# A change to a kernel

A Trainium2 kernel in raw Bass. Each change is traced through the code before it is run; then its result is given, and at the end why.

## The inputs

From the reference program:

~~~python
D_MODEL = 1024
BATCH = 1
SEQ = 256
DEPTH = 1
N_HEADS = 8
HEAD_DIM = 64
ATTN_WIDTH = N_HEADS * HEAD_DIM
ROPE_THETA = 10000.0
MOBA_BLOCK = 256
MOBA_TOPK = 3
Q_CHUNK = 64
SSM_GROUP_SIZE = 16
SSM_GROUPS = 32
SSM_WIDTH = SSM_GROUPS * SSM_GROUP_SIZE
SSM_STATE = 64
DT_MIN = 0.001
DT_MAX = 0.1
IN_WIDTH = SSM_WIDTH + 3 * ATTN_WIDTH + 2 * D_MODEL
N_EXPERTS = 32
TOP_K = 4
D_FF = D_MODEL
SWIGLU_ALPHA = 1.702
SWIGLU_LIMIT = 7.0
MOE_BLOCK = 128
NORM_EPS = 1e-6
NEG_INF = -1e30
DEPTH_2 = 4
N_MIXERS = 3
N_CONV_LAYERS = (DEPTH_2 + 2) // 3
N_POOL_LAYERS = (DEPTH_2 + 1) // 3
N_ATTN_LAYERS = DEPTH_2 // 3
CONV_WIDTH = 3
POOL_WINDOWS = (2, 4, 8, 16)
N_POOL_GROUPS = len(POOL_WINDOWS)
POOL_GROUP_CH = D_MODEL // N_POOL_GROUPS
HEAD_DIM_2 = 128
N_HEADS_2 = D_MODEL // (2 * HEAD_DIM_2)
Q_BLOCK = 128
NUM_BUCKETS = 32
MAX_DISTANCE = 128
D_FF_2 = ((8 * D_MODEL // 3 + 255) // 256) * 256
EPS = 1e-6
_drawn_inputs = setup_inputs
def setup_inputs(seed=0):
    out = dict(first_inputs(seed))
    for name, value in second_inputs(seed + 1).items():
        if name != "x":
            out[name + "_2"] = value
    return out
def setup_inputs(seed=0):
    import zlib
    import numpy as np
    out = dict(_drawn_inputs(seed))
    spreads = {}
    factors = {'ssm_lam_re': 8.0, 'b_gate': 8.0, 'b_up': 8.0, 'b_down': 8.0, 'lambda_k1_2': 8.0}
    for name, (base, spread) in spreads.items():
        noise = np.random.default_rng([zlib.crc32(name.encode()), seed]).standard_normal(out[name].shape)
        drawn = base * np.exp(spread * noise) if base else spread * noise
        out[name] = jnp.asarray(drawn.astype(out[name].dtype))
    for name, factor in factors.items():
        out[name] = (out[name] * factor).astype(out[name].dtype)
    return out
~~~

## The kernel

This version passes the check below. Parts that the changes do not touch are left out, as marked.

~~~python
from contextlib import ExitStack
import numpy as np
import concourse.bass as bass
from concourse import mybir
ALU = mybir.AluOpType
ACT = mybir.ActivationFunctionType
AX_X = mybir.AxisListType.X
F32 = mybir.dt.float32
F32R = mybir.dt.float32r
I32 = mybir.dt.int32
P = 128
T = 256
TT = T // P
D = 1024
KC = D // P
SSM_W = 512
SC = SSM_W // P
GROUPS, STATE, GCH = 32, 64, 16
ST = GROUPS * STATE // P
HEADS, HD = 8, 64
E, TOPK, F = 32, 4, 1024
CAP = 64
HALF = 512
EXTRA = T * TOPK // CAP
BLOCKS = E + EXTRA + 1
PASSES = -(-T // CAP)
LIMIT, ALPHA = 7.0, 1.702
# ... lines 28 to 33 left out
HEADS2, HD2 = 4, 128
# ... lines 35 to 39 left out
PIECE = 16 * P
SLOTS = 12
PRE_SLOTS = 8
RAW = 6
AHEAD = 4
EARLY = 1
EXPERT_PIECES = 12
FFN_PIECES = 3 * FC2
PI = float(np.pi)
ROUND = 1.5 * 2.0 ** 23
ARENA = 17306
# ... lines 51 to 53 left out
class Columns:
    def __init__(self):
        self.n, self.at = 0, {}
    def add(self, name, width):
        self.at[name] = (self.n, width)
# ... lines 59 to 75 stand in the diff
    for g, w in enumerate(POOL_WINDOWS):
        lo, hi = np.maximum(t - w // 2, 0), np.minimum(t + w - 1 - w // 2, T - 1)
        inside = (t[:, None] >= lo[None, :]) & (t[:, None] <= hi[None, :])
# ... lines 79 to 82 left out
    half, exact = BUCKETS // 2, BUCKETS // 4
# ... lines 84 to 87 left out
def constants():
    out = np.zeros((P, CON.n), np.float32)
    def put(name, value):
        at, w = CON.at[name]
# ... lines 92 to 96 left out
    rotate = np.zeros((P, P))
# ... lines 98 to 103 left out
    half = HD // 2
    freq = np.float32(10000.0) ** (-np.arange(half, dtype=np.float32) / np.float32(half))
    put("inv_freq", np.tile(freq, P // half)[:, None])
    put("eps", np.full((P, 1), EPS))
    put("slot", np.tile(np.arange(CAP), (P, 1)))
# ... lines 109 to 114 left out
class Chain:
    def __init__(self, engine, sem):
        self.engine, self.sem, self.n, self.before = engine, sem, 0, 0
    def __call__(self, instruction):
        self.n += 1
        instruction.then_inc(self.sem, 1)
        self.engine.wait_ge(self.sem, self.before + self.n)
ADA_FIRST = 4
# ... lines 123 to 134 left out
PRE = order_ahead_of_experts()
FRONT_SPLITS = ("y_a", 0, 1, 2, "y_s", 3, 4, "h0", 5, "h1", 6)
N_PRE = len(PRE)
GATES_AT = 2 * ADA_FIRST + 8
ATTN_AT = GATES_AT + HEADS + 2 * ADA_HEADS
# ... lines 140 to 155 stand in the diff
RESULTS = 2 * LAYERS + 1
def result_signals():
    table, n = [[("out_done", i + 1) for i in range(4)]], 4
    for layer in range(LAYERS):
        first, end = LAYER_AT[layer], LAYER_AT[layer] + MIXER_PIECES[layer]
# ... lines 161 to 174 left out
GAIN_ROW = [k + (k > POOL_RESULT) for k in range(RESULTS)]
# ... lines 176 to 184 left out
def late_fills(n):
    return n // RAW + 1
def build(nc, io):
    with ExitStack() as ctx:
        sems = {}
        def sem(name):
            if name not in sems:
                sems[name] = ctx.enter_context(nc.semaphore(name))
            return sems[name]
        def sb(name, shape, dt=F32):
            return ctx.enter_context(nc.sbuf_tensor(name, shape, dt))
# ... lines 196 to 215 stand in the diff
        ada_sum = sb("ada_sum", [P, 4 * P])
        coef = sb("coef", [P, 4, KC])
        etab = sb("etab", [P, BLOCKS], I32)
        basetab = sb("basetab", [P, BLOCKS])
        starts = sb("starts", [P, E], I32)
        nblk = sb("nblk", [P, 2], I32)
        lam2 = sb("lam2", [P, 2])
        lam_e = sb("lam_e", [P, 2])
        lam = sb("lam", [P, 1])
        subln = sb("subln", [P, 2])
        with nc.sbuf_tensor("arena", [P, ARENA], F32) as arena:
# ... lines 227 to 235 stand in the diff
            if len(dims) == 2:
                return v.rearrange("p (a b) -> p a b", b=dims[1])
            if len(dims) == 3:
                return v.rearrange("p (a b c) -> p a b c", b=dims[1], c=dims[2])
            return v
        def view(at, *dims):
            return shaped(arena[:, at:at + int(np.prod(dims))], dims)
        def parts(at, *dims):
            return shaped(arena_parts[:, at:at + int(np.prod(dims))], dims)
# ... lines 245 to 266 left out
        (ssm_dt, ssm_th, ssm_k, ssm_sa, ssm_ca, ssm_sin, ssm_cos, ssm_ar, ssm_r, lb_re, lb_im, f_re, f_im, ssm_den, ssm_a,
         ssm_b, pw_re, pw_im, pw_a, pw_b) = (view(10240 + n * ST, ST) for n in range(20))
        ssm_rad = view(16144, ST)
# ... lines 270 to 287 stand in the diff
        posm = view(16640, TT, E)
        wts = view(16704, TT, E)
# ... lines 290 to 296 left out
        owner = view(17208, BLOCKS)
        ahead = view(17208 + BLOCKS, BLOCKS)
        ended = view(14080, BLOCKS, E)
        ada_parts = (ada_sum[:], diagonal[:].rearrange("p a i -> p (a i)"))
# ... lines 301 to 307 stand in the diff
        sum_sq, part_sq, rstd_ln, rstd_out, x_sq, x_ln, rstd_t = (
            stats[:, a:b] for a, b in ((0, 4), (4, 6), (6, 8), (8, 10), (10, 12), (12, 14), (14, 16)))
        h2 = (shaped(x_parts[:], (KC, T)), parts(4096, KC, T))
# ... lines 311 to 313 left out
        stage = view(12544, 3, 2, T)
# ... lines 315 to 329 left out
        psum = ctx.enter_context(nc.psum_tensor("psum", [P, 8, 512], F32))
        def halves(b, n=1):
            return psum[:, b:b + n, :].rearrange("p a (m t) -> p (a m) t", t=T)
        y_a_parts = (parts(4096, SC, T), parts(5120, SC, T))
        y_s_parts = (parts(3072, SC, T), parts(8192, SC, T))
        h_parts = ((parts(12288, 4, T), parts(13312, 4, T)), (parts(10240, 4, T), parts(11264, 4, T)))
# ... lines 336 to 360 stand in the diff
        late = sem("late_pieces_read")
        def wide(half):
            return slice(HALF * half, HALF * half + HALF)
# ... lines 364 to 366 left out
            return 4 * (c // 4) + 2 * (c % 2) + (c % 4) // 2
        def side(half):
# ... lines 369 to 374 stand in the diff
            sp.dma_start(con[:, 0:CON_HEAD], io["con"][:, 0:CON_HEAD]).then_inc(sem("con_in"), 16)
            sp.dma_start(par[:, 0:PAR_HEAD], io["par"][:, 0:PAR_HEAD]).then_inc(sem("par_in"), 16)
            for n, (name, t) in enumerate(PRE):
                if n >= PRE_SLOTS:
                    sp.wait_ge(pieces, n + 1 - PRE_SLOTS)
                sp.dma_start(ring[:, n % PRE_SLOTS, :], io[name][t]).then_inc(full[n % PRE_SLOTS], 16)
                if n == 1:
                    sp.dma_start(x[:], io["x"][:]).then_inc(sem("x_in"), 16)
                if n == 2 * ADA_FIRST:
                    sp.dma_start(con[:, CON_HEAD:], io["con"][:, CON_HEAD:]).then_inc(sem("rest_in"), 16)
                    sp.dma_start(par[:, PAR_HEAD:], io["par"][:, PAR_HEAD:]).then_inc(sem("rest_in"), 16)
                    sp.dma_start(pos_i[:], io["pos"][:]).then_inc(sem("rest_in"), 16)
            sp.wait_ge(sem("phases_read"), 1)
            last_use = [(i, i % PRE_SLOTS) for i in range(N_PRE - PRE_SLOTS, N_PRE)]
# ... lines 389 to 429 stand in the diff
            for layer in range(LAYERS):
                n = LAYER_AT[layer]
                for t in range(MIXER_PIECES[layer]):
                    load_late(n + t, f"w_mix{layer}", t)
                n, t0 = n + MIXER_PIECES[layer], layer * FFN_PIECES
                for t in range(FFN_HEAD + FFN_BODY):
                    load_late(n + t, "w_ffn", t0 + t)
                with sp.Fori(1, FFN_TRIPS) as i:
                    for t in range(FFN_HEAD, FFN_HEAD + FFN_BODY):
                        sp.wait_ge(late, i * FFN_BODY + (n + t + 1 - RAW))
                        sp.dma_start(ring[:, (n + t) % RAW, :], row("w_ffn", i * FFN_BODY + (t0 + t))
                                     ).then_inc(late_full[(n + t) % RAW], 16)
                for t in range(FFN_PIECES - FFN_TAIL, FFN_PIECES):
                    load_late(n + t, "w_ffn", t0 + t)
            for i, (t, half) in enumerate(REGIONS):
                sp.wait_ge(sem("out_ready"), i + 1)
                cols = slice(4 * half, 4 * half + 4)
                sp.dma_start(io["out"][:, cols, tok(t)], x[:, cols, tok(t)]).then_inc(sem("out_written"), 16)
            sp.wait_ge(sem("out_written"), 4 * 16)
        @block.tensor
        def _(pe):
# ... lines 451 to 473 left out
            def next_slot():
                slot = at["piece"] % PRE_SLOTS
# ... lines 476 to 481 left out
            def conditioning(bank, fill=0):
                for half in range(2):
                    slot = next_slot()
                    for k in range(4):
                        last = mm(psum[32 * k:32 * k + 32, bank, :], cond[:, 4 * half + k:4 * half + k + 1].broadcast_to([P, 32]),
                                  ring[:, slot, k * 512:(k + 1) * 512], start=half == 0, stop=half == 1,
                                  skip_group_check=True, tile_position=(0, 32 * k))
# ... lines 489 to 504 left out
            def pair(src, ready=None):
# ... lines 506 to 510 left out
                slot = next_slot()
# ... lines 512 to 553 left out
            def rotate(n):
# ... lines 555 to 564 left out
            for half in range(2):
                slot = next_slot()
# ... lines 567 to 576 left out
            def attend(head):
# ... lines 578 to 581 left out
                for t, n in ((0, P), (1, 2 * P)):
                    out = psum[:, 7, t * P:t * P + n]
                    mm(out, q_a[rows, c, t * P:(t + 1) * P], k_a[rows, c, 0:n], start=t == 0, stop=False,
                       skip_group_check=True)
                    last = mm(out[:, n - P:n], mask_parts[:, 0:P], mask_parts[:, P:2 * P], start=False, stop=True,
                              skip_group_check=True)
# ... lines 588 to 593 left out
            def attend_out(head):
# ... lines 595 to 603 left out
                mm(out[:, P:2 * P], v_a[:, 1, cols], probs_t[:, 2 * P:3 * P], start=False, stop=True,
                   skip_group_check=True).then_inc(sem("attn_done"), 1)
            def gates_of(head, ahead=()):
                pe.wait_ge(sem("pair_read"), 8 + head)
                slot = next_slot()
# ... lines 609 to 644 left out
            def quad(src, b):
                slot = next_slot()
# ... lines 647 to 742 left out
            def gather():
                for t in range(TT):
                    for half in range(2):
                        last = mm(psum[side(half), 6, :], sel[:, t, :], h_tok[:, t, half * HALF:(half + 1) * HALF],
                                  start=t == 0, stop=t == TT - 1, skip_group_check=True)
                last.then_inc(sem("gathered"), 1)
            def turn_gathered(b):
                pe.wait_ge(sem("g_tok_ready"), b + 1)
# ... lines 751 to 769 stand in the diff
                pe.wait_ge(sem("act_ready"), b + 1)
                for m in range(4):
                    last = turn(psum[:, 5, m * P:(m + 1) * P], act_e[:, m * P:(m + 1) * P], ident)
                last.then_inc(sem("act_turned"), 1)
            def turn_places(b):
                pe.wait_ge(sem("gate_read"), b + 1)
                pe.wait_ge(sem("sel_w_ready"), b + 1)
# ... lines 777 to 792 stand in the diff
                for t in range(TT):
                    for half in range(2):
                        last = mm(psum[:, 2 * t + half, :], sel_t[side(half), tok(t)], y_tok[side(half), :],
                                  start=False, stop=False, skip_group_check=True)
                last.then_inc(sem("scatter_done"), 1)
            def last_scatter(b):
                pe.wait_ge(sem("y_tok_ready"), b)
                for t, half in REGIONS:
                    mm(psum[:, 2 * t + half, :], sel_t[side(half), tok(t)], y_tok[side(half), :],
                       start=False, stop=True, skip_group_check=True).then_inc(sem("out_done"), 1)
# ... lines 803 to 833 left out
            blocks = pe.value_load(nblk[0:1, 0:1], min_val=E, max_val=E + EXTRA)
            final = pe.value_load(nblk[0:1, 1:2], min_val=E - 1, max_val=E + EXTRA - 1)
            with pe.Fori(1, final) as b:
                expert = pe.value_load(etab[0:1, bass.ds(b, 1)], min_val=0, max_val=E - 1)
# ... lines 838 to 850 left out
            pe.wait_ge(sem("hg_ready"), blocks)
            pe.wait_ge(sem("picked_ready"), blocks)
            pe.wait_ge(sem("sel_t_ready"), final)
            pe.wait_ge(sem("act_t_ready"), final)
            hidden(0, E - 1)
            hidden(1, E - 1)
# ... lines 857 to 863 stand in the diff
            at["result"] = at["turned"] = at["spread"] = 0
            def next_input(bank):
# ... lines 866 to 888 left out
            def bank_of_pair(reader):
# ... lines 890 to 892 left out
                pair_readers.append((sem(reader), 1 + sum(r[0] is sem(reader) for r in pair_readers)))
# ... lines 894 to 904 left out
            def late_pair(src, reader, ready=None):
                bank = bank_of_pair(reader)
# ... lines 907 to 1119 left out
        def _(act):
# ... lines 1121 to 1127 left out
                    act.wait_ge(sem("rstd_used"), at["norm"] - 1)
# ... lines 1129 to 1171 left out
                    go(squared, halves(at["pair"] % 2), ACT.Square, scale=scale).then_inc(sem("squares_ready"), 1)
                go(dst, halves(at["pair"] % 2), fn, scale=scale).then_inc(sem("pair_read"), 1)
# ... lines 1174 to 1192 left out
            def softmax_exp(head):
# ... lines 1194 to 1196 left out
                for t, m in ((0, P), (1, 2 * P)):
                    last = go(probs[:, t * P:t * P + m], psum[:, 7, t * P:t * P + m], ACT.Exp, bias=sng[:, t:t + 1],
                              scale=HD ** -0.5, accum_out=ssum[:, t:t + 1])
# ... lines 1200 to 1206 left out
            def columns_out(head):
                if head >= 0:
                    act.wait_ge(sem("ada_summed"), ADA_FIRST + head + 1)
                    at_ = 4 * (ADA_FIRST + head)
# ... lines 1211 to 1260 left out
            for i in range(4):
                pair_out(mixed[:, 2 * i:2 * i + 2, :], n, scale=1.0 / 8, squared=squares[:, 2 * i:2 * i + 2, :])
                n += 1
                if i == 1:
                    act.wait_ge(sem("bias_in"), 4 * 16)
                    for at_ in (E, 3 * E):
                        go(high[at_:at_ + E], bias_raw[at_:at_ + E], ACT.Copy).then_inc(sem("bias_split"), 1)
                    for at_ in (0, 2 * E):
                        go(bias[at_:at_ + E], bias_raw[at_:at_ + E], ACT.Copy).then_inc(sem("bias_split"), 1)
                if i == 2:
                    act.wait_ge(sem("line_read"), 2)
                    act.dma_start(line_dram.ap()[:, 0:2 * T - 1], line[:, 0:2 * T - 1]).then_inc(sem("line_out"), 16)
# ... lines 1273 to 1278 left out
            go(strips, psum[:, 2, 0:T], ACT.Copy).then_inc(sem("strips_read"), 1)
            def x_turned_out(t):
                act.wait_ge(sem("tokens_turned"), 2 * t + 1)
                for half in range(2):
                    go(x_t[:, t, wide(half)], psum[:, half, :], ACT.Copy).then_inc(sem("tokens_ready"), 1)
            x_turned_out(0)
            act.dma_start(b_down[0:E, :], io["bias"][0:E, 2 * F:3 * F]).then_inc(sem("b_down_in"), 16)
            act.wait_ge(sem("top_ready"), 1)
            for t in range(TT):
                last = go(wts[:, t, :], lg[:, t, :], ACT.Exp, bias=nv1[:, t:t + 1])
            last.then_inc(sem("route_exp"), 1)
# ... lines 1290 to 1296 stand in the diff
                act.wait_ge(sem("gathered"), b + 1)
                go(g_tok, psum[:, 6, :], ACT.Copy).then_inc(sem("g_tok_ready"), 1)
            def turned_out(b):
                act.wait_ge(sem("g_turned"), b + 1)
                go(hg, psum[:, 6, :].rearrange("p (m h c) -> p m h c", h=2, c=CAP), ACT.Copy).then_inc(sem("hg_ready"), 1)
# ... lines 1302 to 1305 left out
            go(wts_t[0:E, :], psum[0:E, 2, 0:T], ACT.Copy).then_inc(sem("wts_t_ready"), 1)
            def load_gain(row):
                if row >= RESULTS + 1:
                    return
                act.dma_start(gains[:, (row + 1) % 2, :], bass.AP(gain_dram, gain_block(row) * D, [[0, P], [1, D]])
                              ).then_inc(sem(f"gain_in{row % 2}"), 16)
# ... lines 1312 to 1315 left out
            act.dma_start(gain_dram.ap()[0:rows, :], gains_t[:, 0:P]).then_inc(sem("gain_out"), 16)
            for i in range(2):
                act.dma_start(gain_dram.ap()[rows + i * KC:rows + (i + 1) * KC, :], gains_t[0:KC, (i + 1) * P:(i + 2) * P]
                              ).then_inc(sem("gain_out"), 16)
            act.wait_ge(sem("tables"), 2)
# ... lines 1321 to 1327 stand in the diff
                   ).then_inc(sem("act_t_ready"), 1)
            def expert_result(b):
                act.wait_ge(pieces, b * EXPERT_PIECES + (N_PRE + EXPERT_PIECES))
                act.wait_ge(sem("scatter_done"), b + 1)
                go(y_tok, psum[:, 7, :], ACT.Copy).then_inc(sem("y_tok_ready"), 1)
            final = act.value_load(nblk[0:1, 1:2], min_val=E - 1, max_val=E + EXTRA - 1)
# ... lines 1334 to 1339 left out
            g2 = pa("norm_g2", 4 * LAYERS, KC)
            def late_first(n, i=None):
# ... lines 1342 to 1353 stand in the diff
            act.wait_ge(sem("gain_out"), 3 * 16)
            expert_gate(final)
            expert_turned(final)
# ... lines 1357 to 1363 left out
            def result_norm(bank, which=range(4)):
# ... lines 1365 to 1367 left out
                for i, (t, half) in enumerate(regions_of(k)):
# ... lines 1369 to 1377 left out
                    else:
                        step(go(rstd_ln[:, t:t + 1], sum_sq[:, 2 * t + 1:2 * t + 2], ACT.Ln, bias=part_sq[:, t:t + 1],
                                scale=1.0 / D))
                        go(rstd_out[:, t:t + 1], rstd_ln[:, t:t + 1], ACT.Exp, scale=-0.5).then_inc(sem("result_rstd"), 1)
# ... lines 1382 to 1384 left out
            def x_rstd():
                at["x_norm"] += 1
                step(go(x_ln, x_sq, ACT.Ln, bias=co("eps"), scale=1.0 / D))
                go(rstd_t, x_ln, ACT.Exp, scale=-0.5).then_inc(sem("x_rstd"), 1)
# ... lines 1389 to 1417 left out
            for layer in range(LAYERS):
# ... lines 1419 to 1453 left out
                else:
# ... lines 1455 to 1461 left out
                    for t in range(TT):
                        for half in range(2):
                            go(v2[:, t, half * 512:(half + 1) * 512], psum[:, 2 * t + half, :], ACT.Copy,
                               scale=rstd_t[:, t:t + 1]).then_inc(sem("v2_read"), 1)
                    def scores_exp(i):
                        act.wait_ge(sem("max2_ready"), i + 1)
                        for s in range(2):
                            last = go(p2[i % 2][:, s, :], halves(SCORE_BANKS[i % 3])[:, s, :], ACT.Exp,
                                      bias=ng2[:, i % 2, s:s + 1], accum_out=sm2[:, i % 2, s:s + 1])
# ... lines 1471 to 1512 left out
                    act.wait_ge(sem("line_out"), 16)
# ... lines 1514 to 1560 left out
        def _(pool):
            pool.wait_ge(sem("bias_split"), 2)
            for at_ in (E, 3 * E):
                nc.gpsimd.tensor_tensor(bias[at_:at_ + E], bias_raw[at_:at_ + E], high[at_:at_ + E], ALU.subtract
# ... lines 1565 to 1588 stand in the diff
            step = Chain(dve, sem("dve_steps"))
            at = {"norm": 0}
            def tt(out, a, b, op):
                return v.tensor_tensor(out, a, b, op)
            def ts(out, a, s1, s2, op0, op1=ALU.bypass):
                return v.tensor_scalar(out, a, s1, s2, op0, op1)
# ... lines 1595 to 1657 left out
            ada_b, first = pa("ada_b"), 4 * ADA_FIRST
# ... lines 1659 to 1668 left out
                        dve.wait_ge(sem("rstd_used"), at["norm"])
# ... lines 1670 to 1675 left out
                        last.then_inc(sem("rstd_used"), 1)
# ... lines 1677 to 1691 left out
                dve.sem_inc(sem("rstd_used"), 1)
# ... lines 1693 to 1748 left out
            v.tensor_copy(mask_parts[:, P:2 * P], co("causal"))
            turned = view(15616, 2, T)
            for n in range(SC):
# ... lines 1752 to 1759 left out
                if n == 1:
                    c_re, c_im = pa("c_re", ST, 32), pa("c_im", ST, 32)
# ... lines 1762 to 1907 left out
            ts(nblk[:, 1:2], end_[:, E - 1:E], -1.0, None, ALU.add).then_inc(sem("tables"), 1)
# ... lines 1909 to 1911 left out
            blocks = dve.value_load(nblk[0:1, 0:1], min_val=E, max_val=E + EXTRA)
# ... lines 1913 to 1919 left out
            def weigh(b, chosen):
                dve.wait_ge(sem("sel_ready"), b + 1)
                for t in range(TT):
                    last = ts(sel_w[:, t, :].rearrange("p (a s) -> p a s", s=CAP), along(sel[:, t, :], 2), wts[:, t, chosen], None,
                              ALU.mult)
                last.then_inc(sem("sel_w_ready"), 1)
            moe = Chain(dve, sem("dve_expert_steps"))
# ... lines 1927 to 1938 stand in the diff
            def expert_places(b):
                dve.wait_ge(sem("places_turned"), b + 1)
# ... lines 1941 to 1946 stand in the diff
                weigh(b, bass.ds(expert_of(b), 1))
                expert_gate(b)
# ... lines 1949 to 1961 left out
            dve.wait_ge(sem("sel_t_ready"), blocks)
            g2 = pa("norm_g2", 4 * LAYERS, KC)
            at["h"] = at["result"] = at["spread"] = 0
            def late_second(n, i=None):
                if n >= N_LATE:
                    return
                dve.wait_ge(late_high, n + 1 if i is None else i * FFN_BODY + (n + 1))
                low_part(v, n).then_inc(late_low, 1)
            def add_result(bank, which=range(4)):
                k = at["result"]
                row = GAIN_ROW[k]
# ... lines 1973 to 2009 left out
            for layer in range(LAYERS):
# ... lines 2011 to 2152 left out
                with dve.Fori(0, FFN_TRIPS) as i:
                    for buf in range(2):
                        late_second(p + AHEAD + 3 * buf, i)
                        gate_pair(i * FFN_BODY + (p + 3 * buf + 1), i * 2 + (it + 3 + buf), buf)
                        late_second(p + AHEAD + 3 * buf + 1, i)
                        up_pair(i * FFN_BODY + (p + 3 * buf + 2), i * 2 + (it + 3 + buf), buf)
                        late_second(p + AHEAD + 3 * buf + 2, i)
                        hidden_second(i * 2 + (it + 3 + buf), buf)
# ... lines 2161 to 2167 stand in the diff
                    tt(raw, raw, scale.unsqueeze(2).broadcast_to([P, KC, 2, P]), ALU.mult).then_inc(sem("pool_scaled"), 1)
                    up_pair(p - FFN_TAIL + 2, it + FC2, 0)
                    late_second(p)
# ... lines 2171 to 2197 left out
def kernel(**inputs):
# ... lines 2199 to 2202 left out
    par = np.zeros((P, PAR.n), np.float32)
    def put(name, value):
        at, w = PAR.at[name]
# ... lines 2206 to 2227 left out
    arrays["bias"] = np.tile(np.concatenate([a[n][0] for n in ("b_gate", "b_up", "b_down")], 1), (2, 1))
# ... lines 2229 to 2246 left out
    w_exp = np.empty((E, EXPERT_PIECES, P, PIECE), np.float32)
    for name, at in (("w_gate", GATE_AT), ("w_up", UP_AT)):
        w = a[name][0].reshape(E, 2, 4, P, 2, HALF).transpose(4, 0, 1, 3, 2, 5).reshape(2, E, 2, P, PIECE)
        for half in range(2):
# ... lines 2251 to 2273 left out
        for n, (which, i) in enumerate(order):
# ... lines 2275 to 2277 left out
    io = {}
    arrays = {n: np.ascontiguousarray(v) for n, v in arrays.items()}
    for name, v in arrays.items():
        io[name] = nc.dram_tensor("in_" + name, v.shape, mybir.dt.from_np(v.dtype), kind="ExternalInput").ap()
    io["out"] = nc.dram_tensor("result", (P, KC, T), F32, kind="ExternalOutput").ap()
# ... lines 2283 to 2285 left out
~~~

## The check

Each version is built for the chip and then run in the instruction-level simulator with its race detector on. The run must end, and the outputs must be finite and agree with the reference within bounds. A version can fail by a data race, a semaphore race, a deadlock, NaN or inf, wrong values, a read of memory that it has not written, or a refusal by the build. The simulator fills memory that was never written with NaN and refuses most reads of bytes that still belong to an earlier tile.

## Change 1, to the kernel above

~~~diff
--- before.py
+++ after.py
@@ -59,17 +59,18 @@
         self.n += width
 PAR = Columns()
 for _name, _w in (("c", KC), ("ada_b", 6 * KC), ("norm_g", 4 * KC), ("lam_re", ST), ("lam_im", ST), ("log_dt", ST),
-                  ("b_re", SC * P), ("b_im", SC * P), ("c_re", ST * 32), ("c_im", ST * 32), ("ssm_d", SC),
-                  ("router_w", KC * E), ("router_b", E),
+                  ("ssm_d", SC), ("router_w", KC * E), ("router_b", E),
                   ("norm_g2", LAYERS * 4 * KC), ("conv_w", 2 * 3 * KC), ("pool_scale", KC), ("lambdas", 4),
-                  ("subln", 2), ("rel_bias", HEADS2)):
+                  ("subln", 2), ("rel_bias", HEADS2), ("par_pad", 2),
+                  ("b_re", SC * P), ("b_im", SC * P), ("c_re", ST * 32), ("c_im", ST * 32)):
     PAR.add(_name, _w)
 CON = Columns()
 for _name, _w in (("ident", P), ("ones", P), ("eps", 1), ("group_sum", 1),
                   ("before", P), ("flip", P), ("slot", CAP), ("block", BLOCKS), ("one_hot", E),
-                  ("rotate", P), ("causal", P), ("bucket", 2 * T - 1), ("inv_freq", 1)):
+                  ("con_pad", 5), ("rotate", P), ("causal", P), ("bucket", 2 * T - 1), ("inv_freq", 1)):
     CON.add(_name, _w)
-PAR_HEAD, CON_HEAD = PAR.at["b_re"][0], CON.at["before"][0]
+PAR_HEAD, CON_HEAD = PAR.at["ssm_d"][0], CON.at["before"][0]
+assert PAR.n % 8 == 0 and CON.n % 8 == 0
 def window_scales():
     t = np.arange(T)
     out = np.zeros((TT, P, len(POOL_WINDOWS), T), np.float32)
@@ -140,16 +141,23 @@
 def gates_at(head):
     return GATES_AT + head + 2 * min(head, ADA_HEADS)
 GATE_AT, UP_AT, DOWN_AT = (0, 4), (2, 6), 8
-STAGED = 8
-PAIR_PIECES = 2 * EXPERT_PIECES
+STAGED = 4
+DOUBLE = 2 * PIECE
+DOUBLES = EXPERT_PIECES // 2
+PAIR_DOUBLES = 2 * DOUBLES
 EXPERT_PAIRS = (E - 2) // 2
-EXPERT_ORDER = (0, 4, 1, 5, 2, 6, 3, 7, 8, 9, 10, 11)
+DOUBLE_ORDER = (0, 2, 1, 3, 4, 5)
+DOUBLE_READ = (4, 4, 8, 8, 10, 12)
+STRAIGHT = 2
+SPLIT_FIRST = (0, 16, 16, 0)
 GATE_DONE, UP_DONE = 4, 8
+def slot_read(slot):
+    return DOUBLE_READ[slot // 2] if slot < 2 * (DOUBLES - STRAIGHT) else slot + 1
 MIXER_PIECES = (16, 1, 16, 16)
 FFN_HEAD, FFN_BODY, FFN_TRIPS, FFN_TAIL = 5, 6, (FC2 - 3) // 2, 4
 LAYER_AT = [sum(MIXER_PIECES[:i]) + i * FFN_PIECES for i in range(LAYERS)]
 N_LATE = sum(MIXER_PIECES) + LAYERS * FFN_PIECES
-assert EXPERT_PIECES == SLOTS and FFN_BODY == RAW and PAIR_PIECES % STAGED == 0 and E == 2 * EXPERT_PAIRS + 2 and FFN_HEAD + FFN_BODY * FFN_TRIPS == FFN_PIECES - FFN_TAIL
+assert EXPERT_PIECES == SLOTS and FFN_BODY == RAW and PAIR_DOUBLES % STAGED == 0 and DOUBLES - STRAIGHT == STAGED and E == 2 * EXPERT_PAIRS + 2 and FFN_HEAD + FFN_BODY * FFN_TRIPS == FFN_PIECES - FFN_TAIL
 MIXER_H, FFN_H = (0, 0, 3, 5), (1, 2, 4, 6)
 REGIONS = ((0, 0), (0, 1), (1, 0), (1, 1))
 BY_HALF = ((0, 0), (1, 0), (0, 1), (1, 1))
@@ -196,20 +204,27 @@
         with nc.sbuf_tensor("ring", [P, SLOTS, PIECE], F32) as ring:
             pass
         ring_parts = sb("ring_parts", [P, SLOTS, PIECE], F32R)
+        with nc.sbuf_tensor("xh_rows", [P, DOUBLE], F32) as xh_rows:
+            pass
         with nc.sbuf_tensor("x", [P, KC, T], F32) as x:
             pass
         x_parts = sb("x_parts", [P, KC * T], F32R)
         h = sb("h", [P, KC, T])
+        with nc.sbuf_tensor("par_rows", [P, PAR.n + PIECE], F32) as par_rows:
+            pass
         par = sb("par", [P, PAR.n])
-        con = sb("con", [P, CON.n])
-        with nc.sbuf_tensor("front_rows", [P, PIECE], F32) as front_rows:
-            pass
         pos_i = sb("pos_i", [P, T], I32)
         diagonal = sb("diagonal", [P, 4, P])
         rstd = sb("rstd", [P, T])
         rstd_x = sb("rstd_x", [P, T])
         lnv = sb("lnv", [P, T])
         line = sb("line", [HEADS2, 2 * T])
+        with nc.sbuf_tensor("con_parts", [P, CON.n + 2 * P], F32R) as con_parts:
+            pass
+        con = sb("con", [P, CON.n])
+        with nc.sbuf_tensor("mask_rows", [P, 2 * P], F32) as mask_rows:
+            pass
+        mask_parts = sb("mask_parts", [P, 2 * P], F32R)
         ada = sb("ada", [P, 6, KC])
         cond_e = sb("cond_e", [P, KC])
         cond = sb("cond", [P, KC])
@@ -227,9 +242,6 @@
             pass
         arena_parts = sb("arena_parts", [P, ARENA], F32R)
         stats = sb("stats", [P, 16])
-        with nc.sbuf_tensor("mask_rows", [P, 2 * P], F32) as mask_rows:
-            pass
-        mask_parts = sb("mask_parts", [P, 2 * P], F32R)
         line_dram = nc.dram_tensor("line_scratch", [HEADS2, 2 * T], F32, kind="Internal")
         gain_dram = nc.dram_tensor("gain_scratch", [(4 * LAYERS + 2) * KC, P], F32, kind="Internal")
         def shaped(v, dims):
@@ -270,18 +282,27 @@
         ph_re = ring[:, 8:10, :].rearrange("p a (b t) -> p (a b) t", t=T)
         ph_im = ring[:, 10:12, :].rearrange("p a (b t) -> p (a b) t", t=T)
         bias_raw = view(14336, 2, HALF)
-        bias = parts(4096, 2, HALF)
+        bias = shaped(con_parts[:, CON.at["rotate"][0]:], (2, HALF))
         strips = view(15104, T)
         b_down = view(8192, F)
         high = parts(8192, 2, HALF)
         h_tok = view(6144, TT, D)
         y_tok = view(8192, HALF)
-        g_tok = view(13568, HALF)
+        g_tok = ada_sum[:]
         act_t = view(8704, 4, 2, CAP)
         hg = view(9216, 4, 2, CAP)
         sel_t = view(9728, T)
         wts_t = view(9728, T)
         act_e, e_s, e_u, e_g = (view(14080 + n * HALF, HALF) for n in range(4))
+        def by_parity(v):
+            return v.rearrange("p (k q j) -> p k j q", k=2, j=2)
+        def in_order(v):
+            return v.rearrange("p (k j q) -> p k j q", k=2, j=2)
+        def swapped(v):
+            return v.rearrange("p (n k c) -> p k n c", n=2, k=2)
+        def blocks_in_order(v):
+            return v.rearrange("p (k n c) -> p k n c", k=2, n=2)
+        h_columns = h_tok.rearrange("p t (j k n s) -> p t n k j s", j=2, k=4, n=2)
         sel = view(16128, TT, CAP)
         picked_r = parts(16256, P)
         sel_w = view(16384, TT, P)
@@ -301,7 +322,7 @@
         spare = diagonal[:].rearrange("p a i -> p (a i)").rearrange("p (m t) -> p m t", t=T)
         x_t = view(0, TT, D)
         gains = view(2048, 2, D)
-        gains_t = ada_sum[:, 0:3 * P]
+        gains_t = view(15648, 3 * P)
         mix = shaped(h[:].rearrange("p k t -> p (k t)"), (TT, D))
         unused, unused_x = ada_sum[:], view(15872, D)
         spread_t = lnv[:].rearrange("p (t i) -> p t i", i=P)
@@ -336,25 +357,19 @@
         def front_piece(i):
             slot = (ATTN_AT + 2 + i) % PRE_SLOTS
             return ring_parts[:, PRE_SLOTS + i % 4, :], ring_parts[:, slot, :], ring[:, slot, :]
-        ssm_at, dead_at = PAR.at["b_re"][0], CON.at["rotate"][0]
-        staging = ((par[:, ssm_at:ssm_at + PIECE],),
-                   (view(11520, PIECE),),
-                   (view(5120, PIECE // 2), con[:, dead_at:dead_at + 3 * T], mask_rows[:]),
-                   (x[:].rearrange("p k t -> p (k t)"),),
-                   (view(2048, PIECE),),
-                   (h[:].rearrange("p k t -> p (k t)"),),
-                   (front_rows[:],),
-                   (view(9984, 3 * HALF), ada_sum[:]))
-        assert len(staging) == STAGED
+        ssm_at = PAR.at["b_re"][0]
+        staging = (view(9984, DOUBLE), view(2048, DOUBLE), par_rows[:, ssm_at:ssm_at + DOUBLE], xh_rows[:])
+        assert len(staging) == STAGED and ssm_at + DOUBLE == PAR.n + PIECE
         staged_in = [sem(f"staged_in{s}") for s in range(STAGED)]
-        full = [sem(f"weights_in{s}") for s in range(SLOTS)]
-        late_full = staged_in
-        staged_last = [max(n for n in range(EXPERT_PIECES) if (EXPERT_PAIRS * PAIR_PIECES + n) % STAGED == s) for s in range(STAGED)]
-        staged_total = [16 * len(buffers) * ((EXPERT_PAIRS * PAIR_PIECES + n) // STAGED + 1)
-                        for buffers, n in zip(staging, staged_last)]
+        expert_in = [sem(f"expert_in{d}") for d in range(DOUBLES)]
+        full = [sem(f"weights_in{s}") for s in range(PRE_SLOTS)]
+        front_total = [16 * sum(n % PRE_SLOTS == s for n in range(N_PRE)) for s in range(PRE_SLOTS)]
+        late_full = full[:RAW]
+        last_staged = [16 * (EXPERT_PAIRS * (PAIR_DOUBLES // STAGED) + 1) + SPLIT_FIRST[s] for s in range(STAGED)]
+        straight_in = {DOWN_AT: (full[RAW], front_total[RAW]), DOWN_AT + 1: (full[RAW + 1], front_total[RAW + 1]),
+                       DOWN_AT + 2: (staged_in[0], last_staged[0]), DOWN_AT + 3: (staged_in[1], last_staged[1])}
         pieces = sem("pieces_read")
         late_high, late_low = sem("late_weights_high"), sem("late_weights_low")
-        fills_before = [sum(n % PRE_SLOTS == s for n in range(N_PRE)) for s in range(SLOTS)]
         def low_part(engine, n):
             s = n % RAW
             return engine.tensor_tensor(ring_parts[:, s, :], ring[:, s, :], ring_parts[:, RAW + s, :], ALU.subtract)
@@ -369,6 +384,10 @@
             return slice(CAP * half, CAP * half + CAP)
         def row(name, index):
             return io[name][bass.ds(index, 1), :, :].rearrange("a p n -> (a p) n")
+        def double_rows(index):
+            return io["w_exp"][bass.ds(index, 2), :, :].rearrange("a (q j) n -> (a q) (j n)", j=2)
+        def half_rows(index, j):
+            return io["w_exp"][index:index + 2, :, :].rearrange("a (q j) n -> j (a q) n", j=2)[j]
         block = ctx.enter_context(nc.Block())
         @block.sync
         def _(sp):
@@ -389,41 +408,39 @@
             last_use += [(ATTN_AT + 2 + i, PRE_SLOTS + i % 4) for i in (3, 4, 5, 6)]
             for i, n in sorted(last_use):
                 sp.wait_ge(pieces, i + 1)
-                sp.dma_start(ring[:, n, :], io["w_exp"][EXPERT_ORDER[n]]).then_inc(full[n], 16)
-            def stage_piece(n, pair=0):
-                at_ = 0
-                expert, slot = 1 + n // EXPERT_PIECES, n % EXPERT_PIECES
-                for part in staging[n % STAGED]:
-                    width = part.shape[1]
-                    sp.dma_start(part, row("w_exp", pair * PAIR_PIECES + (expert * EXPERT_PIECES + EXPERT_ORDER[slot])
-                                           )[:, at_:at_ + width]).then_inc(staged_in[n % STAGED], 16)
-                    at_ += width
-            def copied(n, pair=0):
-                expert, slot = 1 + n // EXPERT_PIECES, n % EXPERT_PIECES
-                sp.wait_ge(full[slot], pair * 32 + 16 * (expert + fills_before[slot] + 1))
-            stage_piece(0)
-            stage_piece(1)
+                sp.dma_start(ring[:, n, :], half_rows(2 * DOUBLE_ORDER[n // 2], n % 2)).then_inc(expert_in[n // 2], 16)
+            def stage(n, pair=0):
+                expert, d = 1 + n // DOUBLES, n % DOUBLES
+                sp.dma_start(staging[n % STAGED], double_rows(pair * (2 * EXPERT_PIECES) + (expert * EXPERT_PIECES + 2 * DOUBLE_ORDER[d]))
+                             ).then_inc(staged_in[n % STAGED], 16)
+            def stage_half(n, j):
+                sp.dma_start(staging[n][:, j * PIECE:(j + 1) * PIECE], half_rows(EXPERT_PIECES + 2 * DOUBLE_ORDER[n], j)
+                             ).then_inc(staged_in[n], 16)
+            stage(0)
+            stage_half(2, 0)
+            stage_half(1, 1)
             sp.wait_ge(sem("norm_sums"), 3)
-            stage_piece(2)
+            stage_half(1, 0)
+            sp.wait_ge(sem("rstd_used"), 3)
+            sp.wait_ge(sem("line_out"), 16)
+            stage_half(2, 1)
             sp.wait_ge(sem("tokens_turned"), 3)
-            sp.wait_ge(sem("line_out"), 16)
-            for n in range(3, STAGED - 1):
-                stage_piece(n)
-            sp.wait_ge(sem("gain_out"), 3 * 16)
-            stage_piece(STAGED - 1)
+            stage(3)
             with sp.Fori(0, EXPERT_PAIRS) as pair:
-                for n in range(PAIR_PIECES):
-                    copied(n, pair)
-                    stage_piece(n + STAGED, pair)
-            for n in range(EXPERT_PIECES - STAGED):
-                copied(EXPERT_PAIRS * PAIR_PIECES + n)
-                stage_piece(EXPERT_PAIRS * PAIR_PIECES + n + STAGED)
+                for n in range(PAIR_DOUBLES):
+                    expert, d = 1 + n // DOUBLES, n % DOUBLES
+                    sp.wait_ge(expert_in[d], pair * 4 + (2 * expert + 32))
+                    stage(n + STAGED, pair)
             sp.wait_ge(sem("tables"), 2)
+            first = sp.value_load(starts[0:1, E - 1:E], min_val=1, max_val=BLOCKS)
+            for slot in range(2 * (DOUBLES - STRAIGHT), EXPERT_PIECES):
+                sp.wait_ge(pieces, first * EXPERT_PIECES + (N_PRE + slot_read(slot) - EXPERT_PIECES))
+                sp.dma_start(ring[:, slot, :], half_rows((E - 1) * EXPERT_PIECES + 2 * DOUBLE_ORDER[slot // 2], slot % 2)
+                             ).then_inc(straight_in[slot][0], 16)
             blocks = sp.value_load(nblk[0:1, 0:1], min_val=E, max_val=E + EXTRA)
             def load_late(n, name, t):
                 if n < RAW:
-                    copied(EXPERT_PAIRS * PAIR_PIECES + staged_last[n])
-                    sp.wait_ge(pieces, blocks * EXPERT_PIECES + (N_PRE + n + 1 - EXPERT_PIECES))
+                    sp.wait_ge(pieces, blocks * EXPERT_PIECES + (N_PRE + slot_read(n) - EXPERT_PIECES))
                 else:
                     sp.wait_ge(late, n + 1 - RAW)
                 sp.dma_start(ring[:, n % RAW, :], io[name][t]).then_inc(late_full[n % RAW], 16)
@@ -751,19 +768,23 @@
                 for m in range(4):
                     last = turn(psum[:, 6, m * P:(m + 1) * P], g_tok[:, m * P:(m + 1) * P], ident)
                 last.then_inc(sem("g_turned"), 1)
-            def expert_weights(n, expert):
-                pe.wait_ge(full[n], expert * 16 + 16 * (fills_before[n] + 1))
-                return ring[:, n, :]
+            def expert_weights(slot, expert):
+                pe.wait_ge(expert_in[slot // 2], expert * 2 + 32)
+                return ring[:, slot, :]
+            def straight_weights(slot):
+                pe.wait_ge(straight_in[slot][0], straight_in[slot][1] + 16)
+                return ring[:, slot, :]
             def hidden(which, expert, input_ready=None):
                 bank, at_ = 4 + which, 4 * which
-                mm(psum[:, bank, :], picked_r, bias[:, which, :], start=True, stop=False, skip_group_check=True)
+                mm(blocks_in_order(psum[:, bank, :]), picked_r, swapped(bias[:, which, :]), start=True, stop=False, skip_group_check=True)
                 if input_ready is not None:
                     pe.wait_ge(sem("hg_ready"), input_ready)
                 for n in range(2):
-                    w = [expert_weights(at_ + 2 * n + half, expert) for half in range(2)]
+                    w = [expert_weights(at_ + 2 * half + n, expert) for half in range(2)]
                     for k in range(4):
                         for half in range(2):
-                            last = mm(psum[side(half), bank, :], hg[:, k, n, :], w[half][:, k * HALF:(k + 1) * HALF],
+                            last = mm(blocks_in_order(psum[side(half), bank, :]), hg[:, k, n, :],
+                                      swapped(w[half][:, k * HALF:(k + 1) * HALF]),
                                       start=False, stop=n == 1 and k == 3, skip_group_check=True)
                     last.then_inc(pieces, 2)
             def turn_act(b):
@@ -777,16 +798,15 @@
                 for t in range(TT):
                     last = turn(psum[:, 4, tok(t)], sel_w[:, t, :], ident)
                 last.then_inc(sem("places_turned"), 1)
-            def down(b, expert):
+            def down(b, expert, straight=False):
                 pe.wait_ge(sem("act_t_ready"), b + 1)
                 for n in range(4):
-                    w = expert_weights(DOWN_AT + n, expert)
+                    w = straight_weights(DOWN_AT + n) if straight else expert_weights(DOWN_AT + n, expert)
                     for k in range(2):
-                        f = 2 * n + k
                         for half in range(2):
-                            last = mm(psum[side(half), 7, :], act_t[:, f % 4, f // 4, :],
+                            last = mm(psum[side(half), 7, :], act_t[:, 2 * k + n % 2, n // 2, :],
                                       w[:, (2 * k + half) * HALF:(2 * k + half + 1) * HALF],
-                                      start=f == 0, stop=f == KC - 1)
+                                      start=n == 0 and k == 0, stop=n == 3 and k == 1)
                     last.then_inc(pieces, 1)
             def scatter(b):
                 pe.wait_ge(sem("y_tok_ready"), b)
@@ -857,7 +877,7 @@
             turn_act(final)
             scatter(final)
             turn_places(final)
-            down(final, E - 1)
+            down(final, E - 1, straight=True)
             pe.wait_ge(sem("sel_t_ready"), blocks)
             last_scatter(blocks)
             keep_clock(6, 2)
@@ -1290,7 +1310,7 @@
             act.wait_ge(sem("tokens_turned"), 2)
             for t in range(TT):
                 for half in range(2):
-                    go(h_tok[:, t, half * 512:(half + 1) * 512], psum[:, 4 + 2 * t + half, :], ACT.Copy
+                    go(h_columns[:, t, half], psum[:, 4 + 2 * t + half, :].rearrange("p (k s j) -> p k j s", k=4, j=2), ACT.Copy
                        ).then_inc(sem("tokens_ready"), 1)
             x_turned_out(1)
             def gathered_out(b):
@@ -1321,7 +1341,7 @@
             blocks = act.value_load(nblk[0:1, 0:1], min_val=E, max_val=E + EXTRA)
             def expert_gate(b):
                 act.wait_ge(pieces, b * EXPERT_PIECES + (N_PRE + GATE_DONE))
-                go(e_s, psum[:, 4, :], ACT.Sigmoid, scale=ALPHA).then_inc(sem("e_s_ready"), 1)
+                go(in_order(e_s), by_parity(psum[:, 4, :]), ACT.Sigmoid, scale=ALPHA).then_inc(sem("e_s_ready"), 1)
             def expert_turned(b):
                 act.wait_ge(sem("act_turned"), b + 1)
                 go(act_t, psum[:, 5, :].rearrange("p (m h c) -> p m h c", h=2, c=CAP), ACT.Copy
@@ -1342,12 +1362,12 @@
                 if n >= N_LATE:
                     return
                 s, read = n % RAW, n + 1 - RAW
-                arrived = staged_total[s] + 16 * late_fills(n)
+                arrived = front_total[s] + 16 * late_fills(n)
                 if n == LAYER_AT[POOL_LAYER]:
                     act.wait_ge(sem("pool_scaled"), 1)
                 act.wait_ge(late_full[s], arrived if i is None else i * 16 + arrived)
                 if n < RAW:
-                    act.wait_ge(pieces, blocks * EXPERT_PIECES + (N_PRE + n + 1 - RAW))
+                    act.wait_ge(pieces, blocks * EXPERT_PIECES + (N_PRE + slot_read(RAW + n) - EXPERT_PIECES))
                 else:
                     act.wait_ge(late, read if i is None else i * FFN_BODY + read)
                 go(ring_parts[:, RAW + s, :], ring[:, s, :], ACT.Copy).then_inc(late_high, 1)
@@ -1565,24 +1585,28 @@
                                         ).then_inc(sem("bias_ready"), 1)
             pool.wait_ge(sem("tables"), 1)
             pool.wait_ge(sem("sel_ready"), 2)
-            def move_pieces(expert, first, pair=0):
-                for slot in range(EXPERT_PIECES):
-                    n = (expert - 1) * EXPERT_PIECES + slot
-                    buffers = staging[n % STAGED]
-                    pool.wait_ge(staged_in[n % STAGED], pair * (16 * len(buffers) * (PAIR_PIECES // STAGED))
-                                 + 16 * len(buffers) * (n // STAGED + 1))
-                    pool.wait_ge(pieces, first * EXPERT_PIECES + (N_PRE + slot + 1 - EXPERT_PIECES))
-                    at_ = 0
-                    for part in buffers:
-                        width = part.shape[1]
-                        nc.gpsimd.tensor_copy(ring[:, slot, at_:at_ + width], part).then_inc(full[slot], 16 * width // PIECE)
-                        at_ += width
+            def move_doubles(expert, first, pair):
+                for d in range(DOUBLES):
+                    n = (expert - 1) * DOUBLES + d
+                    buffer_ = n % STAGED
+                    pool.wait_ge(staged_in[buffer_], pair * (16 * (PAIR_DOUBLES // STAGED)) + (16 * (n // STAGED + 1) + SPLIT_FIRST[buffer_]))
+                    pool.wait_ge(pieces, first * EXPERT_PIECES + (N_PRE + DOUBLE_READ[d] - EXPERT_PIECES))
+                    for j in range(2):
+                        nc.gpsimd.tensor_copy(ring[:, 2 * d + j, :], staging[buffer_][:, j * PIECE:(j + 1) * PIECE]).then_inc(expert_in[d], 1)
             with pool.Fori(0, EXPERT_PAIRS) as pair:
                 for expert in (1, 2):
                     first = pool.value_load(starts[0:1, bass.ds(pair * 2 + expert, 1)], min_val=1, max_val=BLOCKS)
-                    move_pieces(expert, first, pair)
+                    move_doubles(expert, first, pair)
             first = pool.value_load(starts[0:1, E - 1:E], min_val=1, max_val=BLOCKS)
-            move_pieces(E - 1, first)
+            for d in range(DOUBLES - STRAIGHT):
+                pool.wait_ge(staged_in[d], last_staged[d])
+                pool.wait_ge(pieces, first * EXPERT_PIECES + (N_PRE + DOUBLE_READ[d] - EXPERT_PIECES))
+                for j in range(2):
+                    nc.gpsimd.tensor_copy(ring[:, 2 * d + j, :], staging[d][:, j * PIECE:(j + 1) * PIECE]).then_inc(expert_in[d], 1)
+            for d in range(DOUBLES - STRAIGHT, DOUBLES):
+                for slot in (2 * d, 2 * d + 1):
+                    pool.wait_ge(straight_in[slot][0], straight_in[slot][1] + 16)
+                pool.sem_inc(expert_in[d], 2)
         @block.vector
         def _(dve):
             v = nc.vector
@@ -1927,12 +1951,12 @@
             MOE_STEPS = 2
             def expert_gate(b):
                 dve.wait_ge(sem("e_s_ready"), b + 1)
-                ts(e_g, psum[:, 4, :], LIMIT, None, ALU.min).then_inc(sem("gate_read"), 1)
+                ts(in_order(e_g), by_parity(psum[:, 4, :]), LIMIT, None, ALU.min).then_inc(sem("gate_read"), 1)
                 dve.wait_ge(sem("gate_read"), b + 1)
                 moe(stt(e_g, e_s, SIGMOID_LIMIT, e_g, ALU.min, ALU.mult))
             def expert_product(b):
                 dve.wait_ge(pieces, b * EXPERT_PIECES + (N_PRE + UP_DONE))
-                moe(ts(e_u, psum[:, 5, :], LIMIT, -LIMIT, ALU.min, ALU.max))
+                moe(ts(in_order(e_u), by_parity(psum[:, 5, :]), LIMIT, -LIMIT, ALU.min, ALU.max))
                 dve.wait_ge(sem("act_turned"), b)
                 stt(act_e, e_u, 1.0, e_g, ALU.add, ALU.mult).then_inc(sem("act_ready"), 1)
                 dve.wait_ge(sem("act_ready"), b + 1)
@@ -1941,6 +1965,7 @@
                 dve.wait_ge(sem("scatter_done"), b + 1)
                 v.tensor_copy(sel_t, psum[:, 4, 0:T]).then_inc(sem("sel_t_ready"), 1)
             final = dve.value_load(nblk[0:1, 1:2], min_val=E - 1, max_val=E + EXTRA - 1)
+            dve.wait_ge(sem("gain_out"), 3 * 16)
             with dve.Fori(0, final) as b:
                 moe.before, moe.n = b * MOE_STEPS, 0
                 e_next = expert_of(b + 1)
@@ -2161,7 +2186,7 @@
                 p = n + FFN_PIECES
                 if layer == POOL_LAYER - 1:
                     gate_pair(p - FFN_TAIL + 1, it + FC2, 0)
-                    dve.wait_ge(late_full[p % RAW], staged_total[p % RAW] + 16 * late_fills(p))
+                    dve.wait_ge(late_full[p % RAW], front_total[p % RAW] + 16 * late_fills(p))
                     dve.wait_ge(sem(f"gain_in{POOL_ROW % 2}"), 16 * (POOL_ROW // 2 + 1))
                     raw = ring[:, p % RAW, :].rearrange("p (a k c) -> p a k c", k=2, c=P)
                     scale = gains[:, (POOL_ROW + 1) % 2, :].rearrange("p (a c) -> p a c", c=P)
~~~

### Trace

1. The hunks, in order.
- PAR and CON column orders change: `b_re`, `b_im`, `c_re`, `c_im` go last, and pads are added.
- Constants change: `STAGED` goes from 8 to 4, and `DOUBLE`, `DOUBLE_ORDER`, `DOUBLE_READ`, `STRAIGHT`, `SPLIT_FIRST` and `slot_read` are new.
- SBUF: `xh_rows`, `par_rows` and `con_parts` become aliases, `front_rows` goes, and `mask_rows` moves behind `con`.
- Views: `bias` goes to `con_parts`, `g_tok` to `ada_sum`, `gains_t` to arena 15648. Permuting views are added.
- Semaphores: `expert_in[0..5]` is new, `full` has 8 entries, `late_full = full[:6]`, and `straight_in` reuses `full[6]`, `full[7]`, `staged_in[0]` and `staged_in[1]`.
- sync: doubled loads, then four straight loads, then late loads.
- tensor: slot indices and operand orders. scalar: `h_columns` and `e_s`. gpsimd: `move_doubles`. vector: `in_order` reads and a wait on `gain_out`.

2. Layout sizes. PAR: 8+48+32+16+16+16+4+256+32+128+48+8+4+2+4+2 = 624, then 2048, so 2672 = 8*334. CON: 258+128+128+64+49+32+5 = 664, then 128+128+511+1 gives 1432 = 8*179. Both asserts hold. After `par` come `pos_i` 256, `diagonal` 512, `rstd` 256, `rstd_x` 256, `lnv` 256 and `line` 512, in all 2048 = PIECE, which `par_rows` covers. `x_parts` plus `h` is 4096 = DOUBLE. `bias` needs 1024 columns: 768 from `rotate` on plus 256 of mask. Removing `front_rows` frees no space: it was an alias.

3. Does the permuted data still multiply matching features? `half_rows` puts row 2q+j of piece a on partition 64a+q. For gate half 0, slot j partition 64a+q, block k is feature 512a+128k+2q+j. `h_columns` sends column 128k+2s+j of half a to j*512+128k+64a+s. After gather and turn, `hg[:, k, j]` has partition 64a+s. They agree. `expert_weights(at_ + 2 * half + n)` gives slots 0,2 then 1,3 for gate, which `DOUBLE_ORDER` (0,2,...) fills with half 0 and half 1.

4. Output side. `swapped` moves column 256n+128k+c to bank column 256k+128n+c. `by_parity` takes 256k+2q+j into 256k+128j+q. With q = 64n+q', partition q of block 2k+j is feature 512h+256n+128k+2q'+j. Down slot n has j = n%2 and pieces 8+2(n//2)+a, so its rows are 512(n//2)+256a+128k+2q'+j. `act_t[:, 2 * k + n % 2, n // 2, :]` is that feature. Bias uses the same `swapped`. The arithmetic is right, and each operand has at most three free dimensions.

5. Read counts. Each hidden step adds 2: slots 0,2 are read at 2 and slots 1,3 at 4, so `DOUBLE_READ` 4,4 is right. Up gives 8,8; down gives 9..12, so 10,12 and `slot_read(slot) = slot + 1` match. Late loads into slots 0..5 wait 4,4,4,4,8,8 in the last block. The high copies wait `slot_read(6..11)` = 8,8,9,10,11,12. These close.

6. `expert_in`. Two front DMAs give 32 and each expert adds 2. PE waits `expert * 2 + 32`; sync waits `pair * 4 + (2 * expert + 32)`. Pair 0 expert 1: 34. Pair 14 expert 2 (expert 30): 56+36 = 92 = 60+32. For expert 31, d = 4,5, pool adds 2 after both straight loads, so a looped block of expert 31 sees 94. No deadlock appears: sync has issued all staging before it waits for expert 30's reads.

7. First fills. Buffer 0 gets 16, buffers 1 and 2 get 32 by halves, buffer 3 gets 16. Pool waits 16*(0+1)+SPLIT_FIRST = 16,32,32,16, each the full sum. The next `stage` on the buffer follows `expert_in[d]` of the copy that emptied it, so no two fills overlap on one semaphore here.

8. Arena lifetimes. Buffer 0 is 9984..14079, buffer 1 is 2048..6143. `sel_t` ends at 9984, `h_tok` begins at 6144, `act_e` begins at 14080. `gains_t` 15648..16031 lies inside `e_g` 15616..16127, and `dve.wait_ge(sem("gain_out"), 3 * 16)` stands before the first `e_g` write. `bias` now overwrites `bucket` at ACT's i == 1, while `line_read` is waited only at i == 2. The lines that read `bucket` are left out, so this stays open.

9. The straight loads. Is each semaphore quiet when reused? Slots 8 and 9 use `full[6]`, `full[7]` at `front_total`; those fills were read long ago, as `pieces` shows. Slots 10 and 11 use `staged_in[0]` and `staged_in[1]`. `last_staged[0]` = 16*(15*3+1) = 736 and `last_staged[1]` = 752.

10. Follow buffer 0 at the end. In pair 14, n = 8, sync waits `expert_in[2]` >= 92 and issues `stage(12, 14)`, the load that lifts `staged_in[0]` from 720 to 736. It then waits expert 30's d = 3,4,5, `tables`, and `pieces` up to `first * 12 + N_PRE - 1` for slot 10. All those come from pool copies of expert 30, the vector engine's `tables` and PE reads of earlier blocks. None needs expert 31's double 0 to have landed. Sync then issues the slot 10 load, which adds 16 on the same `staged_in[0]`.

11. Pool meanwhile does `pool.wait_ge(staged_in[d], last_staged[d])`, 736 for d = 0. With both loads outstanding, 736 can be reached from 720 by slot 10's increments, or by a mix, while the staged double is incomplete. Does queue order save it? No: the Trainium skill's DMA page says completion is not FIFO per issuing engine, and that two DMAs in flight sharing a semaphore can fill each other's count. A wait by sync on `expert_in[0]` >= 94 would have separated them, and no printed line has one. Buffer 1 and slot 11 have the same shape at 752.

12. Does the old code's rule cover this? The old `copied(n, pair)` preceded every refill of a staging buffer, so its semaphore never had two staging fills open. The straight loads drop that link and keep only `pieces`. PE's final wait of `straight_in + 16` is the full sum and is sound.

13. Weighing: sizes, permutations, slot counts and most lifetimes close. The `bucket` overwrite is undecided from the printed lines. The firm fault is the unordered increments of `staged_in[0]` and `staged_in[1]` against pool's waits for 736 and 752. In simulated time the staged load would usually be long finished, so values would be right, but the order is missing on every schedule. The forecast is that the detector reports a semaphore race there. A pass is left possible if it judges only by the actual timing or orders one queue's DMAs.

Verdict before the run: it fails with a semaphore race (chance of passing: 36 in 100).

### Result

The version failed with a semaphore race.

~~~text
SemaphoreRace: SP (I-317) increments semaphore 100:staged_in0 from 736 to 752 and is not ordered after Pool (I-11716)'s wait for it >= 736, which can be met by SP (I-267) (incremented it to 736) and also by this update: on hardware the wait may pass after either.
~~~

## Trying a fix

Steps 10 and 11 found this: `SP (I-317)` is the slot 10 load taking `staged_in0` to 752 beside Pool's wait for 736. SP must first see `expert_in[0]` at 94; slot 11 needs `expert_in[1]` at 94, since `staged_in[1]` goes from 752 to 768.

~~~diff
--- before.py
+++ after.py
@@ -436,4 +436,6 @@
             for slot in range(2 * (DOUBLES - STRAIGHT), EXPERT_PIECES):
                 sp.wait_ge(pieces, first * EXPERT_PIECES + (N_PRE + slot_read(slot) - EXPERT_PIECES))
+                if slot >= DOWN_AT + 2:
+                    sp.wait_ge(expert_in[slot - DOWN_AT - 2], (E - 1) * 2 + 32)
                 sp.dma_start(ring[:, slot, :], half_rows((E - 1) * EXPERT_PIECES + 2 * DOUBLE_ORDER[slot // 2], slot % 2)
                              ).then_inc(straight_in[slot][0], 16)
~~~

Pool reaches 94 on `expert_in[0]` and `expert_in[1]` only by copies behind its waits for 736 and 752, so both straight loads become ordered after those waits. Those copies need `pieces` at offset 4, below the 11 and 12 that SP already awaits, so no cycle forms. The remaining risk is a fault hidden so far, such as the `bucket` overwrite left open in step 8. Chance of passing: 80 in 100.

The patched version passed the check.

The run confirms that the added order clears the race and closes no cycle; the patched version was not run on a chip. The patch cures the fault. It gives up issuing the loads of slots 10 and 11 ahead of Pool's copies of expert 31's doubles 0 and 1. The slot 11 wait mends the twin, which no run tested alone. The pass settles the `bucket` risk only for the simulator.

## Why change 1 failed

An increment that a wait for at least a count does not count, but that can meet it in a counted one's place, must be ordered after that wait or after the increments it counts; here it is neither. The message names Pool's wait and the two increments that can meet it. The Trainium skill's DMA page gives the hazard behind it: a later load's early completions can fill an earlier one's count on a shared semaphore. Before the change `copied` guarded each refill of a buffer, and only staging loads raised `staged_in` at that point. On a chip Pool could copy a buffer that is partly old; that harm is not run.

The trace in hindsight. The forecast was right. Step 11 decided it, with step 10 supplying the order of issue; the 720, 736, 752 and 94 in those steps recount correctly. Step 8 left the overwrite of `bucket` open because its readers stand in left-out lines. The patched version leaves `bias` where the change put it and passes, which suggests that the simulator accepts the overwrite but settles nothing on a chip. The remark in step 13 that the staged load is usually long finished is a guess, not run.

To carry over. When a load is moved onto a semaphore that another engine still waits on, check that the load's increment is ordered after that wait, or after the increments that the wait counts. A wait of the issuing engine that can be met before both does not order it.
